# A change to a kernel

A Trainium2 kernel in raw Bass for eight cores. Each change is traced through the code before it is run; then its result is given, and at the end why.

## The inputs

From the reference program:

~~~python
D_MODEL = 1024
BATCH = 1
SEQ = 2048
DEPTH = 1
CHUNK = 64
Q_BLOCK = 128
CONV_WIDTH = 31
D_CONV = D_MODEL // 2
N_HEADS = 4
HEAD_DIM = 64
V_DIM = 2 * HEAD_DIM
D_ATTN = N_HEADS * V_DIM
D_QK = N_HEADS * 2 * HEAD_DIM
N_BRANCH = 2
EPS = 1e-6
IN_GROUPS = (2 * D_CONV, D_CONV, D_QK, D_QK, D_ATTN, D_ATTN, N_BRANCH * D_MODEL)
D_IN = 2 * D_CONV + D_CONV + 2 * D_QK + 2 * D_ATTN + N_BRANCH * D_MODEL
kernel_name = "hybrid_conformer_conv_diff_attn_gated_block"
_drawn_inputs = setup_inputs
def setup_inputs(seed: int = 0) -> dict:
    key = jax.random.key(seed)
    ks = jax.random.split(key, 17)
    n = jax.random.normal
    L = DEPTH
    return {
        "x": n(ks[0], (BATCH, SEQ, D_MODEL), jnp.float32),
        "w_in": n(ks[1], (L, D_MODEL, D_IN), jnp.float32) * D_MODEL ** -0.5,
        "conv_w": n(ks[2], (L, CONV_WIDTH, D_CONV), jnp.float32) * CONV_WIDTH ** -0.5,
        "conv_b": n(ks[3], (L, D_CONV), jnp.float32) * 0.01,
        "conv_ln_g": 1.0 + 0.05 * n(ks[4], (L, D_CONV), jnp.float32),
        "conv_ln_b": 0.01 * n(ks[5], (L, D_CONV), jnp.float32),
        "w_conv_proj": n(ks[6], (L, D_CONV, D_MODEL), jnp.float32) * D_CONV ** -0.5,
        "lambda_q1": 0.1 * n(ks[7], (L, HEAD_DIM), jnp.float32),
        "lambda_k1": 0.1 * n(ks[8], (L, HEAD_DIM), jnp.float32),
        "lambda_q2": 0.1 * n(ks[9], (L, HEAD_DIM), jnp.float32),
        "lambda_k2": 0.1 * n(ks[10], (L, HEAD_DIM), jnp.float32),
        "subln_g": 1.0 + 0.05 * n(ks[11], (L, V_DIM), jnp.float32),
        "w_attn_proj": n(ks[12], (L, D_ATTN, D_MODEL), jnp.float32) * D_ATTN ** -0.5,
        "w_out": n(ks[13], (L, D_MODEL, D_MODEL), jnp.float32) * D_MODEL ** -0.5,
        "norm_pre_g": 1.0 + 0.05 * n(ks[14], (L, D_MODEL), jnp.float32),
        "norm_post_g": 1.0 + 0.05 * n(ks[15], (L, D_MODEL), jnp.float32),
    }
def setup_inputs(seed=0):
    import zlib
    import numpy as np
    out = dict(_drawn_inputs(seed))
    spreads = {}
    factors = {'conv_b': 7.372,
     'conv_ln_b': 8.0,
     'lambda_k1': 21.696,
     'lambda_q2': 21.562,
     'lambda_k2': 40.224,
     'lambda_q1': 8.0}
    for name, (base, spread) in spreads.items():
        noise = np.random.default_rng([zlib.crc32(name.encode()), seed]).standard_normal(out[name].shape)
        drawn = base * np.exp(spread * noise) if base else spread * noise
        out[name] = __import__('jax').numpy.asarray(drawn.astype(out[name].dtype))
    for name, factor in factors.items():
        out[name] = (out[name] * factor).astype(out[name].dtype)
    return out
~~~

## The kernel

This version passes the check below. Parts that the changes do not touch are left out, as marked.

~~~python
import numpy as np
import concourse.bass as bass
from concourse import mybir
F32 = mybir.dt.float32
F32R = mybir.dt.float32r
ALU = mybir.AluOpType
ACT = mybir.ActivationFunctionType
CORES = 8
P = 128
SEQ = 2048
D_MODEL = 1024
D_CONV = 512
N_HEADS = 4
HEAD_DIM = 64
MAPS = 2
CHUNK = 64
TAPS = 31
PAD = TAPS - 1
# ... lines 19 to 21 left out
BANK = 512
BANKS = 8
KD = D_MODEL // P
CT = D_CONV // P
TILES = SEQ // P
OWN = 2
SEG = P + PAD
OWN_T = OWN * SEG
HALO_TILES = -(-OWN_T // P)
HALO_ROWS = -(-OWN_T // HALO_TILES)
STEPS = OWN * N_HEADS
Q_SCALE = HEAD_DIM ** -0.5
A_IN, B_IN, KEY, VALUE, Z_CONV, QUERY, Z_ATTN, GATE0, GATE1, GATE2, GATE3, CONV_OUT = range(12)
GROUPS = 12
CHUNKS = 4
CHUNK_COLS = 1024
LATE_CHUNKS = 4 + KD
GROUP_COLUMN = {A_IN: 0, B_IN: 512, Z_CONV: 1024, QUERY: 1536, KEY: 2048, VALUE: 2560, Z_ATTN: 3072,
                GATE0: 3584, GATE1: 4096, GATE2: 4608, GATE3: 5120}
# ... lines 41 to 46 stand in the diff
def step_tile(s):
    return STEP_ORDER[s][0]
def step_head(s):
    return STEP_ORDER[s][1]
def last_step(tile):
    return max(s for s in range(STEPS) if step_tile(s) == tile)
def key_blocks(s):
    return (step_tile(s) + 1) * SEQ // OWN // BANK
PAIR = 2
def pieces(s):
    return [(b, m) for b in range(key_blocks(s) // PAIR) for m in range(MAPS)]
FRONT = {2: 2, 3: 2, 4: 2, 5: 1, 6: 2, 7: 2}
TURNED = 2
COPIES_BETWEEN = (4, 5)
SEAM = TILES - 2
def map_parts(s):
    return sum(key_blocks(before) // PAIR for before in range(s + 1))
def scores_of(s):
    return [("s", s, *piece) for piece in pieces(s)] if s < STEPS else []
FIRST = [(("a", 0), 0), (("a", 1), 1), (("a", 2), 2), (("a", 3), 3), (("ssq",), 7), (("b", 0), 4), (("b", 1), 5),
         (("rstd",), 7), (("b", 2), 6), (("b", 3), 7)]
def middle_jobs():
    def tokens(t):
        return [("k", t), ("v", t), ("k_t", t)]
    def own(kind):
        return [(kind, i) for i in range(OWN)]
    jobs = [("zc", c) for c in range(CT)] + tokens(0) + own("q")
    jobs += tokens(1) + own("za") + own("g0")
    jobs += tokens(2) + own("g1") + own("g2")
    jobs += tokens(3) + own("g3")
    jobs += tokens(4) + tokens(5) + own("conv_t")
    jobs += tokens(6) + own("conv_back")
# ... lines 79 to 132 left out
class Memory:
    def __init__(self, nc):
        self.nc = nc
        self.base = (nc.sbuf_base + 63) // 64 * 64
    def at(self, name, offset, shape, dtype=F32):
        return self.nc.alloc_sbuf_tensor_at(name, shape, dtype, offset=self.base + offset)
KB = 1024
def build(nc, dram):
    from contextlib import ExitStack
    with ExitStack() as ctx:
        program(nc, ctx, dram)
def program(nc, ctx, dram):
    mem = Memory(nc)
    place = [0]
    def fixed(name, shape, dtype=F32):
        size = int(np.prod(shape[1:])) * 4
        tensor = mem.at(name, place[0], shape, dtype)
        place[0] += (size + 31) // 32 * 32
        return tensor
# ... lines 152 to 163 stand in the diff
    ln_rstd = fixed("ln_rstd", [P, OWN])
    halo_mean = fixed("halo_mean", [P, HALO_TILES])
    halo_rstd = fixed("halo_rstd", [P, HALO_TILES])
    own_mean = fixed("own_mean", [P, OWN])
    own_rstd = fixed("own_rstd", [P, OWN])
    ssq = fixed("ssq", [P, TILES])
    mean_sq = fixed("mean_sq", [P, TILES])
    rstd = fixed("rstd", [P, TILES])
    value_scale = fixed("value_scale", [P, TILES])
    minus_half = fixed("minus_half", [P, 4])
    lam = fixed("lam", [P, 10])
    row_max = fixed("row_max", [P, 2, 2, MAPS])
    neg_max = fixed("neg_max", [P, 2, MAPS])
    row_sum = fixed("row_sum", [P, STEPS, MAPS])
    coef = fixed("coef", [P, STEPS, 2])
    o_ssq = fixed("o_ssq", [P, STEPS])
    o_eps = fixed("o_eps", [P, STEPS])
    o_var = fixed("o_var", [P, STEPS])
    o_rstd = fixed("o_rstd", [P, STEPS])
# ... lines 183 to 192 left out
    own_hi = fixed("own_hi", [P, KD, OWN_T], F32R)
    own_lo = fixed("own_lo", [P, KD, OWN_T], F32R)
# ... lines 195 to 202 left out
    q_twice = mem.at("q_twice", ro + 18 * KB, [P, 2, MAPS, 2, HEAD_DIM])
# ... lines 204 to 208 left out
    assert mem.base + r0 + 64 * KB <= nc.sbuf_usable_end, (mem.base + r0 + 64 * KB, nc.sbuf_usable_end)
    keys = mem.at("keys", r1, [P, N_HEADS, MAPS, SEQ], F32R)
    values_at = r1 + 64 * KB
    values = mem.at("values", values_at, [P, TILES, D_CONV])
    kv_hi = [mem.at(f"kv_hi{n}", r0 + 32 * KB * n, [P, KD, BANK], F32R) for n in range(2)]
    kv_lo = [mem.at(f"kv_lo{n}", r0 + 32 * KB * n + 16 * KB, [P, KD, BANK], F32R) for n in range(2)]
    kv_raw = [mem.at(f"kv_raw{n}", r0 + 32 * KB * n + 16 * KB, [P, KD, BANK]) for n in range(2)]
    strip = [r1 + 8 * KB * n for n in range(2 * N_HEADS)]
    ring_at = [(strip[2 * u] + 4 * KB, strip[2 * u + 1] + 4 * KB) for u in range(4)] + [(extra_at, extra_at + 4 * KB)]
    w_hi = [mem.at(f"w_hi{u}", at[0], [P, CHUNK_COLS], F32R) for u, at in enumerate(ring_at)]
    w_lo = [mem.at(f"w_lo{u}", at[1], [P, CHUNK_COLS], F32R) for u, at in enumerate(ring_at)]
    w_raw = [mem.at(f"w_raw{u}", at[1], [P, CHUNK_COLS]) for u, at in enumerate(ring_at)]
    b_hi = [mem.at(f"b_hi{u}", strip[2 * u], [P, CHUNK_COLS], F32R) for u in range(CHUNKS)]
    b_lo = [mem.at(f"b_lo{u}", strip[2 * u + 1], [P, CHUNK_COLS], F32R) for u in range(CHUNKS)]
    b_raw = [mem.at(f"b_raw{u}", strip[2 * u + 1], [P, CHUNK_COLS]) for u in range(CHUNKS)]
    x_hi = [mem.at(f"x_hi{u}", rx + 8 * KB * u, [P, KD, P], F32R) for u in range(2)]
    x_lo = [mem.at(f"x_lo{u}", rx + 8 * KB * u + 4 * KB, [P, KD, P], F32R) for u in range(2)]
    x_raw = [mem.at(f"x_raw{u}", rx + 8 * KB * u + 4 * KB, [P, KD, P]) for u in range(2)]
# ... lines 227 to 234 stand in the diff
    gate_out_at = values_at + 12 * KB
    gate_piece = mem.at("gate_piece", gate_out_at, [P, OWN, BANK])
    place[0] = values_at + 16 * KB
    conv_in = fixed("conv_in", [P, CT, OWN_T])
    ln_rows = mem.at("ln_rows", values_at + 16 * KB, [P, OWN, D_CONV])
    conv_out_at = place[0]
    conv_out = fixed("conv_out", [P, CT, OWN * P])
    conv_lo = mem.at("conv_lo", conv_out_at, [P, CT, OWN * P], F32R)
    z_conv_at = place[0]
    z_conv = fixed("z_conv", [P, CT, OWN * P])
    conv_hi = mem.at("conv_hi", z_conv_at, [P, CT, OWN * P], F32R)
    rstd_cols = fixed("rstd_cols", [P, OWN_T])
    summed = fixed("summed", [P, HALO_TILES * HALO_ROWS])
    assert place[0] <= r0
    late_raw_at = [extra_at, extra_at + 4 * KB, rx + 8 * KB, rx + 12 * KB]
    late_raw = [mem.at(f"late_raw{u}", at, [P, CHUNK_COLS]) for u, at in enumerate(late_raw_at)]
    scores = mem.at("scores", r0, [P, 2, MAPS, SEQ])
    probs, probs_t = [], []
# ... lines 253 to 258 left out
    late_hi = [mem.at(f"late_hi{n}", at, [P, 2, D_MODEL], F32R) for n, at in enumerate(late_at)]
    late_lo = [mem.at(f"late_lo{n}", at + 8 * KB, [P, 2, D_MODEL], F32R) for n, at in enumerate(late_at)]
    attn_hi = mem.at("attn_hi", rx, [P, OWN, CT, P], F32R)
    attn_lo = mem.at("attn_lo", rx + 4 * KB, [P, OWN, CT, P], F32R)
    mixed_at = [q_parts_at, values_at + 24 * KB]
    mixed = [mem.at(f"mixed{i}", at, [P, D_MODEL]) for i, at in enumerate(mixed_at)]
    gate_back = mem.at("gate_back", distance_at, [P, OWN, D_MODEL])
    conv_back = mem.at("conv_back", r0 + 32 * KB, [P, OWN, D_MODEL])
    x_own = mem.at("x_own", values_at, [P, OWN, D_MODEL])
    post_g = mem.at("post_g", q_raw_at, [P, D_MODEL])
    mixed_parts_at = [r0 + 48 * KB, values_at + 8 * KB]
    mixed_hi = [mem.at(f"mixed_hi{i}", at, [P, KD, P], F32R) for i, at in enumerate(mixed_parts_at)]
    mixed_lo = [mem.at(f"mixed_lo{i}", at + 4 * KB, [P, KD, P], F32R) for i, at in enumerate(mixed_parts_at)]
    gained = mem.at("gained", values_at + 16 * KB, [P, OWN, D_MODEL])
    squares = mem.at("squares", late_raw_at[2], [P, OWN, 2, BANK])
    banks = ctx.enter_context(nc.psum_tensor("banks", [P, BANKS, BANK], F32))
    def sem(name):
        return ctx.enter_context(nc.semaphore(name))
    filled = [sem(f"filled{b}") for b in range(BANKS)]
# ... lines 278 to 284 stand in the diff
    w_loaded = [sem(f"w_loaded{u}") for u in range(RING)]
    w_hi_ready, w_lo_ready, w_used = sem("w_hi_ready"), sem("w_lo_ready"), sem("w_used")
    b_loaded = [sem(f"b_loaded{j}") for j in range(CHUNKS)]
    b_hi_ready, b_lo_ready = sem("b_hi_ready"), sem("b_lo_ready")
    kv_loaded = [[sem(f"kv_loaded{n}{j}") for j in range(CHUNKS)] for n in range(2)]
    kv_hi_ready = [sem(f"kv_hi_ready{n}") for n in range(2)]
    kv_lo_ready = [sem(f"kv_lo_ready{n}") for n in range(2)]
    rows_loaded = [sem("rows_loaded_early"), sem("rows_loaded_late0"), sem("rows_loaded_late1")]
    own_mean_ready, own_rstd_ready, diag_ready = sem("own_mean_ready"), sem("own_rstd_ready"), sem("diag_ready")
    ssq_ready, mean_sq_ready = sem("ssq_ready"), sem("mean_sq_ready")
    rstd_ready, value_scale_ready = sem("rstd_ready"), sem("value_scale_ready")
    b_sigmoid, conv_in_ready, conv_step, z_silu = sem("b_sigmoid"), sem("conv_in_ready"), sem("conv_step"), sem("z_silu")
    ln_step, ln_var_ready, ln_rstd_ready = sem("ln_step"), sem("ln_var_ready"), sem("ln_rstd_ready")
    conv_act, conv_hi_ready, conv_lo_ready = sem("conv_act"), sem("conv_hi_ready"), sem("conv_lo_ready")
    sub_gain_set, attn_gate_set = sem("sub_gain_set"), sem("attn_gate_set")
    gate_spilled = [sem(f"gate_spilled{n}") for n in range(4)]
    gate_c_loaded, conv_spilled = sem("gate_c_loaded"), sem("conv_spilled")
    lam_step, lam_exp = sem("lam_step"), sem("lam_exp")
    x_loaded = [sem("x_loaded0"), sem("x_loaded1")]
# ... lines 304 to 327 left out
        engine.wait_ge(drained[b], count)
    def drains(job):
        return drained[PLACE[job][0]]
    def wait_late_split(engine, chunk):
        mine = late_by_vector(chunk)
        engine.wait_ge(late_lo_vector if mine else late_lo_pool,
                       len([c for c in range(chunk + 1) if late_by_vector(c) == mine]))
    def wait_used(engine, n):
        group, j = STREAM[n // CHUNKS], n % CHUNKS
        if j == CHUNKS - 1:
            wait_filled(engine, LAST_JOB[group])
        else:
            engine.wait_ge(w_used, (CHUNKS - 1) * (n // CHUNKS) + j + 1)
    def own_cols(i):
        return slice(i * SEG + PAD, (i + 1) * SEG)
    def rows_slot(t):
        return 0 if t < EARLY_ROWS else 1 + (t - EARLY_ROWS) % 2
    def rows_tile(t):
        return rows_early if t < EARLY_ROWS else rows_late[(t - EARLY_ROWS) % 2]
# ... lines 347 to 362 stand in the diff
                if n >= RING:
                    wait_used(sp, n - RING)
                sp.dma_start(w_raw[n % RING][:, :], dram["w_early"][CHUNKS * group + j, :, :])\
                    .then_inc(w_loaded[n % RING], 16)
        def load_b(j):
            sp.dma_start(b_raw[j][:, :], dram["w_early"][CHUNKS * B_IN + j, :, :]).then_inc(b_loaded[j], 16)
        def load_kv(n, j):
            sp.dma_start(kv_raw[n][:, 2 * j:2 * j + 2, :].rearrange("p k c -> p (k c)"),
                         dram["w_early"][CHUNKS * (KEY, VALUE)[n] + j, :, :]).then_inc(kv_loaded[n][j], 16)
        def load_x(t):
            if t == 1:
                wait_filled(sp, ("rstd",))
                sp.wait_ge(lam_step, 2)
            elif t >= 2:
                wait_filled(sp, ("v", t - 2))
            sp.dma_start(x_raw[t % 2][:, :, :].rearrange("p k c -> p (k c)"), dram["x_cols"][t, :, :])\
                .then_inc(x_loaded[t % 2], 16)
        def load_rows(t):
            if t == 0:
                sp.wait_ge(summed_step, 2 * CHUNKS - 1)
                sp.wait_ge(own_lo_ready, KD)
            elif t < EARLY_ROWS:
                sp.wait_ge(ssq_ready, t)
            elif t < EARLY_ROWS + 2:
                wait_filled(sp, ("g3", OWN - 1))
            else:
                sp.wait_ge(ssq_ready, t - 1)
            sp.dma_start(rows_tile(t)[:, :], dram["x_rows"][t, :, :]).then_inc(rows_loaded[rows_slot(t)], 16)
        def spill_gates(n):
# ... lines 392 to 404 stand in the diff
            load_kv(0, j)
        load_rows(0)
        for j in range(CHUNKS):
            load_kv(1, j)
        load_x(1)
        load_rows(1)
        load_stream(QUERY)
        load_x(2)
        load_rows(2)
        load_stream(Z_ATTN)
        load_stream(GATE0, (0,))
        load_x(3)
        load_rows(3)
        load_stream(GATE0, (1, 2, 3))
        load_stream(GATE1)
        spill_gates(0)
        load_stream(GATE2, (0,))
        load_x(4)
        load_rows(4)
# ... lines 424 to 434 left out
        for n in range(2):
            sp.wait_ge(gate_spilled[n], 16)
            sp.dma_start(gate_c[:, :, n * BANK:(n + 1) * BANK], dram["gate_spill"][n]).then_inc(gate_c_loaded, 16)
        for t in range(6, TILES):
# ... lines 439 to 441 left out
            if t == 10:
# ... lines 443 to 445 left out
                sp.dma_start(dram["conv_spill"], gate_c[:, :, :]).then_inc(conv_spilled, 16)
        def load_late(n):
# ... lines 448 to 453 left out
            sp.dma_start(late_raw[n % LATE_SLOTS][:, :], dram["w_late"][n, :, :])\
# ... lines 455 to 458 left out
        sp.dma_start(post_g[:, :], dram["norm_post"].to_broadcast((P, D_MODEL))).then_inc(post_g_loaded, 16)
        for job in scores_of(STEPS - 1):
            wait_drained(sp, job)
        for n in range(2):
            sp.wait_ge(gate_spilled[2 + n], 16)
            sp.dma_start(gate_back[:, :, n * BANK:(n + 1) * BANK], dram["gate_spill"][2 + n])\
# ... lines 465 to 467 left out
        sp.dma_start(conv_back[:, :, :], dram["conv_spill"]).then_inc(conv_back_loaded, 16)
# ... lines 469 to 473 left out
        sp.dma_start(x_own[:, :, :], dram["own_rows"].rearrange("i p d -> p i d")).then_inc(x_own_loaded, 16)
        for i in range(OWN):
            for half in range(2):
                sp.wait_ge(y_ready, 2 * i + half + 1)
                cols = slice(half * BANK, (half + 1) * BANK)
                sp.dma_start(dram["y"][i, :, cols], gained[:, i, cols]).then_inc(y_stored, 16)
        sp.wait_ge(y_stored, 16 * OWN * 2)
    @block.scalar
    def _(act):
        def split_own(k):
            act.wait_ge(first_own_loaded if k == 0 else own_loaded[k // 2], 16)
            nc.scalar.activation(own_hi[:, k, :], own_raw[:, k, :], ACT.Copy, scale=norm_g[:, k:k + 1])\
                .then_inc(own_hi_ready, 1)
        def square_own(j):
            if j >= 2:
                act.wait_ge(summed_step, 2 * (j - 2) + 1)
            nc.scalar.activation(squared[j % 2][:, :, :], own_raw[:, 2 * j:2 * j + 2, :], ACT.Square)\
                .then_inc(squared_ready, 1)
        def split_first(k):
            part = slice(k * BANK, (k + 1) * BANK)
            act.wait_ge((first_w_loaded, w_loaded[0])[k], 16)
            nc.scalar.copy(w_hi[0][:, part], w_raw[0][:, part]).then_inc((first_w_hi, w_hi_ready)[k], 1)
# ... lines 496 to 500 left out
        def split_b(j):
            act.wait_ge(b_loaded[j], 16)
            nc.scalar.copy(b_hi[j][:, :], b_raw[j][:, :]).then_inc(b_hi_ready, 1)
        def split_kv(n, j):
            act.wait_ge(kv_loaded[n][j], 16)
            for k in (2 * j, 2 * j + 1):
                nc.scalar.activation(kv_hi[n][:, k, :], kv_raw[n][:, k, :], ACT.Copy, scale=norm_g[:, k:k + 1])\
                    .then_inc(kv_hi_ready[n], 1)
        def split_x(t):
            act.wait_ge(x_loaded[t % 2], 16 * (t // 2 + 1))
            nc.scalar.copy(x_hi[t % 2][:, :, :], x_raw[t % 2][:, :, :]).then_inc(x_hi_ready, 1)
        def measure(t):
            turn = t + 1 if t < EARLY_ROWS else (t - EARLY_ROWS) // 2 + 1
            act.wait_ge(rows_loaded[rows_slot(t)], 16 * turn)
            nc.scalar.activation(rows_tile(t)[:, :], rows_tile(t)[:, :], ACT.Square, accum_out=ssq[:, t:t + 1])\
                .then_inc(ssq_ready, 1)
        def project_out(job, i, out, func):
            wait_filled(act, job)
            nc.scalar.activation(out, bank(job), func, scale=own_rstd[:, i:i + 1]).then_inc(drains(job), 1)
        def gates_out(n):
            if n >= 1:
                act.wait_ge(gate_spilled[n - 1], 16)
            for i in range(OWN):
                project_out((f"g{n}", i), i, gate_piece[:, i, :], ACT.Sigmoid)
        def sigmoid_b(c):
# ... lines 526 to 532 stand in the diff
                for c in range(CT):
                    done = nc.scalar.activation(conv_out[:, c, i * P:(i + 1) * P], bank(job)[:, c * P:(c + 1) * P],
                                                ACT.Silu, bias=ln_bias[:, c:c + 1], scale=ln_gain[:, c:c + 1])
                done.then_inc(drains(job), 1)
        def scale_keys(t):
            wait_filled(act, ("k", t))
            act.wait_ge(rstd_ready, t + 1)
            if t >= 2:
                wait_filled(act, ("k_t", t - 2))
            nc.scalar.activation(k_rows[:, t % 2, :], bank(("k", t)), ACT.Copy,
                                 scale=rstd[:, t:t + 1]).then_inc(drains(("k", t)), 1)
        def split_keys(t):
            wait_filled(act, ("k_t", t))
            turned = bank(("k_t", t)).rearrange("p (h c) -> p h c", h=N_HEADS)
# ... lines 547 to 561 stand in the diff
        square_own(0)
        for j in range(1, CHUNKS):
            split_own(2 * j)
            split_own(2 * j + 1)
            split_w(A_IN, (j,))
            square_own(j)
        for j in range(CHUNKS):
            split_b(j)
        act.wait_ge(lam_step, 2)
        for j in range(2):
            nc.scalar.activation(lam[:, 2 + j:3 + j], lam[:, j:j + 1], ACT.Exp).then_inc(lam_exp, 1)
        split_w(Z_CONV, (0, 1))
        wait_filled(act, ("rstd",))
        nc.scalar.copy(rstd_cols[:, :], bank(("rstd",))[:, 0:OWN_T]).then_inc(drains(("rstd",)), 1)
        split_w(Z_CONV, (2, 3))
        split_x(0)
        split_kv(0, 0)
        split_kv(0, 1)
        split_kv(0, 2)
# ... lines 581 to 590 left out
        for c in range(CT):
# ... lines 592 to 727 left out
        for n in LATE_IN_STEP[STEPS + 1]:
            split_late(n)
        split_mixed(0)
        for n in LATE_IN_STEP[STEPS + 2]:
            split_late(n)
        measure_out(STEPS - 1)
        split_attention(1)
        square_rows(0, 0)
        split_mixed(1)
        square_rows(0, 1)
        for half in range(2):
            square_rows(1, half)
    @block.gpsimd
    def _(pool):
        nc.gpsimd.memset(ones[:, :], 1.0).then_inc(const_set, 1)
        nc.gpsimd.memset(summed[:, OWN_T:], 0.0).then_inc(const_set, 1)
        nc.gpsimd.memset(minus_half[:, :], -0.5)
        nc.gpsimd.memset(ident[:, :], 0.0).then_inc(const_set, 1)
# ... lines 746 to 752 stand in the diff
        nc.gpsimd.tensor_tensor(halo_rstd[0:HALO_ROWS, :], halo_mean[0:HALO_ROWS, :],
                                minus_half[0:HALO_ROWS, 0:HALO_TILES], ALU.pow).then_inc(own_rstd_ready, 1)
        pool.wait_ge(const_set, 4)
        pool.wait_ge(own_rstd_ready, 1)
        for j in range(HALO_TILES):
            nc.gpsimd.tensor_scalar(diag[0:HALO_ROWS, j, :], ident[0:HALO_ROWS, 0:HALO_ROWS],
                                    halo_rstd[0:HALO_ROWS, j:j + 1], 1.0, ALU.mult, ALU.mult).then_inc(diag_ready, 1)
        nc.gpsimd.tensor_tensor(own_rstd[:, :], own_mean[:, :], minus_half[:, 0:OWN], ALU.pow)\
            .then_inc(own_rstd_ready, 1)
        def make_rstd(t):
            pool.wait_ge(ssq_ready, t + 1)
            nc.gpsimd.tensor_scalar(mean_sq[:, t:t + 1], ssq[:, t:t + 1], 1.0 / D_MODEL, EPS, ALU.mult, ALU.add)\
                .then_inc(mean_sq_ready, 1)
            pool.wait_ge(mean_sq_ready, t + 1)
            nc.gpsimd.tensor_tensor(rstd[:, t:t + 1], mean_sq[:, t:t + 1], minus_half[:, 0:1], ALU.pow)\
                .then_inc(rstd_ready, 1)
            if t == 0:
                pool.wait_ge(lam_step, 9)
# ... lines 771 to 783 left out
        nc.gpsimd.tensor_tensor(rows, rows, sub_gain[:, :].unsqueeze(1).broadcast_to([P, OWN * N_HEADS, P]),
# ... lines 785 to 809 left out
        def double_query(s):
# ... lines 811 to 815 left out
            for m in range(MAPS):
                done = nc.gpsimd.tensor_scalar(q_twice[:, s % 2, m, :, :],
                                               rows[:, m, :].unsqueeze(1).broadcast_to([P, 2, HEAD_DIM]),
# ... lines 819 to 841 left out
    def _(dve):
# ... lines 843 to 849 left out
        def split_own(k):
            dve.wait_ge(own_hi_ready, k + 1)
            nc.vector.scalar_tensor_tensor(out=own_lo[:, k, :], in0=own_raw[:, k, :], scalar=norm_g[:, k:k + 1],
                                           in1=own_hi[:, k, :].bitcast(F32), op0=ALU.mult, op1=ALU.subtract)\
                .then_inc(own_lo_ready, 1)
        def add_squares(j):
            dve.wait_ge(squared_ready, j + 1)
            pair = squared[j % 2]
            if j == 0:
                nc.vector.tensor_tensor(summed[:, 0:OWN_T], pair[:, 0, :], pair[:, 1, :], ALU.add).then_inc(summed_step, 1)
# ... lines 860 to 862 left out
            nc.vector.tensor_tensor(summed[:, 0:OWN_T], summed[:, 0:OWN_T], pair[:, 0, :], ALU.add)\
                .then_inc(summed_step, 1)
        def split_b(j):
            dve.wait_ge(b_hi_ready, j + 1)
            subtract_high(b_lo[j][:, :], b_raw[j][:, :], b_hi[j][:, :], b_lo_ready)
        def split_kv(n, j):
            for k in (2 * j, 2 * j + 1):
                dve.wait_ge(kv_hi_ready[n], k + 1)
                nc.vector.scalar_tensor_tensor(out=kv_lo[n][:, k, :], in0=kv_raw[n][:, k, :], scalar=norm_g[:, k:k + 1],
# ... lines 872 to 876 left out
        def drain_a(c):
            wait_filled(dve, ("a", c))
            nc.vector.tensor_tensor(conv_in[:, c, :], bank(("a", c))[:, 0:OWN_T], rstd_cols[:, :], ALU.mult)\
                .then_inc(drains(("a", c)), 1)
        def drain_b(c):
# ... lines 882 to 884 left out
            nc.vector.tensor_tensor(b_rows[:, c % 2, :], bank(("b", c))[:, 0:OWN_T], rstd_cols[:, :], ALU.mult)\
# ... lines 886 to 898 left out
        def conv_taps(first, end):
            for tap in range(first, end):
                for c in range(CT):
                    src = conv_in[:, c, :].rearrange("p (i n) -> p i n", i=OWN)[:, :, tap:tap + P]
                    dst = conv_out[:, c, :].rearrange("p (i n) -> p i n", i=OWN)
                    if tap == 0:
                        dve.wait_ge(conv_in_ready, c + 1)
                        nc.vector.tensor_scalar(dst, src, taps[:, c, 0:1], conv_bias[:, c:c + 1], ALU.mult, ALU.add)\
                            .then_inc(conv_step, 1)
                        continue
                    dve.wait_ge(conv_step, CT * (tap - 1) + c + 1)
                    nc.vector.scalar_tensor_tensor(out=dst, in0=src, scalar=taps[:, c, tap:tap + 1], in1=dst,
# ... lines 911 to 934 left out
        def gate_conv(i, half):
            job = ("yc", i, half)
            cols = slice(half * BANK, (half + 1) * BANK)
# ... lines 938 to 941 left out
        def split_keys(t):
# ... lines 943 to 945 left out
            for m in range(MAPS):
                high = slice(m * HEAD_DIM, (m + 1) * HEAD_DIM)
                low = slice((1 - m) * HEAD_DIM, (2 - m) * HEAD_DIM)
# ... lines 949 to 981 left out
        def subtract_maps(s):
# ... lines 983 to 985 left out
            for b in range(key_blocks(s) // PAIR):
                part = slice(b * PAIR * BANK, (b + 1) * PAIR * BANK)
                nc.vector.scalar_tensor_tensor(out=probs[s][:, part], in0=scores[:, s % 2, 1, part],
                                               scalar=coef[:, s, 1:2], in1=scores[:, s % 2, 0, part],
                                               op0=ALU.mult, op1=ALU.add).then_inc(probs_ready, 1)
        def gate_out(s):
            job = ("pv", s)
            i, cols = step_tile(s), slice(step_head(s) * P, (step_head(s) + 1) * P)
# ... lines 994 to 1009 left out
        def mix(i, half):
            job = ("ya", i, half)
            cols = slice(half * BANK, (half + 1) * BANK)
# ... lines 1013 to 1018 left out
        def apply_gain(i, half):
            job = ("out", i, half)
            cols = slice(half * BANK, (half + 1) * BANK)
# ... lines 1022 to 1024 left out
        def finish_rows(i):
# ... lines 1026 to 1034 left out
            for half in range(2):
                cols = slice(half * BANK, (half + 1) * BANK)
# ... lines 1037 to 1040 left out
        def set_distance(b):
            part = distance[:, b * BANK:(b + 1) * BANK]
# ... lines 1043 to 1046 left out
                dve.wait_ge(masks_step, done)
            nc.vector.tensor_scalar(masks[:, :], part, position[:, 1:2], MASKED, ALU.is_ge, ALU.mult)\
                .then_inc(masks_step, 1)
            dve.wait_ge(masks_step, done + 1)
            nc.vector.tensor_scalar(part, part, position[:, 0:1], None, ALU.subtract).then_inc(masks_step, 1)
            dve.wait_ge(masks_step, done + 2)
            nc.vector.scalar_tensor_tensor(out=part, in0=part, scalar=-1.0, in1=part, op0=ALU.mult, op1=ALU.min)\
                .then_inc(masks_step, 1)
            dve.wait_ge(masks_step, done + 3)
            nc.vector.tensor_tensor(part, part, masks[:, :], ALU.add).then_inc(masks_step, 1)
        def split_mixed(i):
            for g in range(2):
                dve.wait_ge(mixed_hi_ready, 2 * i + g + 1)
                part = slice(4 * g, 4 * (g + 1))
                subtract_high(mixed_lo[i][:, part, :].rearrange("p k c -> p (k c)"), bank(("m_t", i, g)),
                              mixed_hi[i][:, part, :].rearrange("p k c -> p (k c)"), drains(("m_t", i, g)))
        for j in range(CHUNKS):
            split_own(2 * j)
# ... lines 1065 to 1077 stand in the diff
                                ALU.mult, ALU.add).then_inc(own_mean_ready, 1)
        done = nc.vector.tensor_scalar(own_mean[:, :], sums[:, HALO_TILES:HALO_TILES + OWN], 1.0 / D_MODEL, EPS,
                                       ALU.mult, ALU.add)
        done.then_inc(own_mean_ready, 1)
        dve.wait_ge(own_mean_ready, 2)
        nc.vector.engine_nop().then_inc(drains(("ssq",)), 1)
        dve.wait_ge(lam_exp, 2)
        nc.vector.tensor_tensor(lam[:, 4:5], lam[:, 3:4], lam[:, 2:3], ALU.subtract).then_inc(lam_step, 1)
        dve.wait_ge(lam_step, 3)
        nc.vector.tensor_scalar(lam[:, 5:6], lam[:, 4:5], -LAMBDA_INIT, None, ALU.add).then_inc(lam_step, 1)
        dve.wait_ge(lam_step, 4)
        nc.vector.tensor_scalar(lam[:, 6:7], lam[:, 5:6], -1.0, 1.0, ALU.mult, ALU.max).then_inc(lam_step, 1)
        dve.wait_ge(lam_step, 5)
        nc.vector.tensor_tensor(lam[:, 7:8], lam[:, 6:7], lam[:, 5:6], ALU.max).then_inc(lam_step, 1)
        dve.wait_ge(lam_step, 6)
        nc.vector.reciprocal(lam[:, 8:9], lam[:, 7:8]).then_inc(lam_step, 1)
        dve.wait_ge(lam_step, 7)
        nc.vector.tensor_scalar(lam[:, 9:10], lam[:, 8:9], lam[:, 8:9], EPS, ALU.mult, ALU.mult).then_inc(lam_step, 1)
        dve.wait_ge(lam_step, 8)
# ... lines 1097 to 1099 left out
        for c in range(CT):
# ... lines 1101 to 1119 left out
        for c in range(CT):
            drain_z(c)
        neg_lambda = lam[:, 5:6]
        conv_taps(0, 2)
# ... lines 1124 to 1128 left out
        conv_taps(2, 6)
        split_x(2)
        conv_taps(6, 9)
        split_w(Z_ATTN, (0, 1))
        conv_taps(9, 10)
        split_w(Z_ATTN, (2, 3))
        conv_taps(10, 12)
        split_w(GATE0, (0,))
        conv_taps(12, 13)
# ... lines 1138 to 1142 left out
        conv_taps(13, 15)
        split_w(GATE0, (3,))
        split_w(GATE1, (0,))
        conv_taps(15, 17)
        split_w(GATE1, (1,))
        conv_taps(17, 18)
        split_w(GATE1, (2, 3))
        conv_taps(18, 20)
        split_w(GATE2, (0,))
        conv_taps(20, 21)
# ... lines 1153 to 1156 left out
        conv_taps(21, 22)
        split_w(GATE2, (2,))
        conv_taps(22, 24)
        split_w(GATE2, (3,))
        split_w(GATE3, (0,))
        conv_taps(24, 26)
        split_w(GATE3, (1,))
        split_w(GATE3, (2, 3))
        conv_taps(26, 28)
# ... lines 1166 to 1170 left out
        conv_taps(28, 31)
# ... lines 1172 to 1260 left out
    def _(pe):
# ... lines 1262 to 1272 left out
        def three(out, high, low, w_high, w_low, first, last):
            for part, (a, w) in enumerate(((high, w_high), (low, w_high), (high, w_low))):
                done = nc.tensor.matmul(out, a, w, start=first and part == 0, stop=last and part == 2)
# ... lines 1276 to 1278 left out
        def channels(slot, k, c):
            cols = slice((k % 2) * BANK + c * P, (k % 2) * BANK + (c + 1) * P)
            return w_hi[slot][:, cols], w_lo[slot][:, cols]
        outs = [claim(("a", c))[:, 0:OWN_T] for c in range(CT)]
        for j in range(CHUNKS):
            pair = (2 * j, 2 * j + 1)
            for part in range(3):
                for k in pair:
                    if part == 0:
# ... lines 1288 to 1292 left out
                    elif part == 1:
# ... lines 1294 to 1296 left out
                    for c in range(CT):
                        wh, wl = channels(stream_at(A_IN, j) % RING, k, c)
                        last = k == KD - 1 and part == 2
                        done = nc.tensor.matmul(outs[c], wl if part == 2 else wh,
                                                own_lo[:, k, :] if part == 1 else own_hi[:, k, :],
                                                start=k == 0 and part == 0, stop=last)
# ... lines 1303 to 1306 left out
        def sum_squares():
# ... lines 1308 to 1313 left out
            for i in range(OWN):
                done = nc.tensor.matmul(out[:, HALO_TILES + i:HALO_TILES + i + 1], summed[:, own_cols(i)], ones[:, 0:1],
# ... lines 1316 to 1324 left out
        for c in range(CT):
            out = claim(("b", c))
            for k in range(KD):
                pe.wait_ge(b_lo_ready, k // 2 + 1)
                cols = slice((k % 2) * BANK + c * P, (k % 2) * BANK + (c + 1) * P)
                done = three(out[:, 0:OWN_T], b_hi[k // 2][:, cols], b_lo[k // 2][:, cols],
                             own_hi[:, k, :], own_lo[:, k, :], k == 0, k == KD - 1)
# ... lines 1332 to 1339 left out
        def token_rows(kind, t):
# ... lines 1341 to 1343 left out
            for k in range(KD):
                pe.wait_ge(kv_lo_ready[n], k + 1)
                done = three(out, x_hi[t % 2][:, k, :], x_lo[t % 2][:, k, :], kv_hi[n][:, k, :], kv_lo[n][:, k, :],
                             k == 0, k == KD - 1)
# ... lines 1348 to 1356 left out
        def own_channels(kind, group):
            outs = [claim((kind, c)) for c in range(CT)]
            for j in range(CHUNKS):
                wait_w(group, j)
                for c in range(CT):
                    for k in (2 * j, 2 * j + 1):
                        own = [part[:, k, :].rearrange("p (i n) -> p i n", i=OWN)[:, :, PAD:SEG]
                               for part in (own_hi, own_lo)]
                        done = three(outs[c][:, 0:OWN * P].rearrange("p (i n) -> p i n", i=OWN),
                                     *channels(stream_at(group, j) % RING, k, c), *own, k == 0, k == KD - 1)
# ... lines 1367 to 1370 left out
        def own_rows(kind, group):
            outs = [claim((kind, i)) for i in range(OWN)]
            for j in range(CHUNKS):
                wait_w(group, j)
                slot = stream_at(group, j) % RING
                for i in range(OWN):
                    for k in (2 * j, 2 * j + 1):
                        cols = slice((k % 2) * BANK, (k % 2 + 1) * BANK)
                        done = three(outs[i], own_hi[:, k, own_cols(i)], own_lo[:, k, own_cols(i)],
                                     w_hi[slot][:, cols], w_lo[slot][:, cols], k == 0, k == KD - 1)
# ... lines 1381 to 1384 left out
        def conv_out_rows():
            pe.wait_ge(conv_lo_ready, 1)
            for i in range(OWN):
                for half in range(2):
                    out = claim(("yc", i, half))
                    for c in range(CT):
                        wait_w(CONV_OUT, c)
                        slot = stream_at(CONV_OUT, c) % RING
                        cols = slice(half * BANK, (half + 1) * BANK)
                        own = slice(i * P, (i + 1) * P)
                        done = three(out, conv_hi[:, c, own], conv_lo[:, c, own], w_hi[slot][:, cols],
                                     w_lo[slot][:, cols], c == 0, c == CT - 1)
# ... lines 1397 to 1410 left out
        pe.wait_ge(conv_step, TAPS * CT)
        for i in range(OWN):
            turn(("conv_t", i), [conv_out[:, c, i * P:(i + 1) * P] for c in range(CT)])
        tokens(6)
        for i in range(OWN):
            wait_drained(pe, ("conv_t", i))
            turn(("conv_back", i), [ln_rows[:, i, c * P:(c + 1) * P] for c in range(CT)])
# ... lines 1418 to 1424 left out
        def score(s, b, m):
# ... lines 1426 to 1430 left out
            for half in range(PAIR):
                block = PAIR * b + half
                for part in range(2):
                    done = nc.tensor.matmul(out[:, half * BANK:(half + 1) * BANK], q_parts[:, s % 2, m, part, :],
                                            keys[:, step_head(s), m, block * BANK:(block + 1) * BANK],
                                            start=part == 0, stop=part == 1)
# ... lines 1437 to 1458 left out
        def late(n, half):
            cols = slice(half * BANK, (half + 1) * BANK)
# ... lines 1461 to 1473 left out
        def project_mixed(i, half, k_tiles):
            job = ("out", i, half)
            out = claim(job) if k_tiles[0] == 0 else bank(job)
            for k in k_tiles:
# ... lines 1478 to 1480 left out
                done = three(out, mixed_hi[i][:, k, :], mixed_lo[i][:, k, :], *late(CHUNKS + k, half),
                             k == 0, k == KD - 1)
            if k_tiles[-1] == KD - 1:
# ... lines 1484 to 1515 left out
        project_mixed(0, 0, range(KD))
# ... lines 1517 to 1520 left out
        project_mixed(0, 1, range(2, KD // 2))
        turn_mixed(1)
        project_mixed(0, 1, range(KD // 2, KD))
        for half in range(2):
            project_mixed(1, half, range(KD))
def kernel(x, w_in, conv_w, conv_b, conv_ln_g, conv_ln_b, w_conv_proj, lambda_q1, lambda_k1, lambda_q2,
           lambda_k2, subln_g, w_attn_proj, w_out, norm_pre_g, norm_post_g):
    import concourse.bacc as bacc
    from concourse.bass_utils import run_bass_kernel_spmd
    def columns(w):
        return np.ascontiguousarray(w[0].reshape(-1, P).T)
    def chunked(w):
        if w.shape[1] == BANK:
            w = w.reshape(CHUNKS, 2, P, BANK).transpose(0, 2, 1, 3)
        return w.reshape(-1, P, CHUNK_COLS)
    early = []
    for group in range(GROUPS):
        if group == CONV_OUT:
            early.append(chunked(w_conv_proj[0]))
        else:
            early.append(chunked(w_in[0][:, GROUP_COLUMN[group]:GROUP_COLUMN[group] + BANK]))
    rows = np.ascontiguousarray(x[0])
    shared = {
        "w_early": np.ascontiguousarray(np.concatenate(early)),
# ... lines 1545 to 1559 stand in the diff
        firsts = [P * (core + CORES * i) for i in range(OWN)]
# ... lines 1561 to 1571 stand in the diff
    dram["y"] = nc.dram_tensor("y", (OWN, P, D_MODEL), F32, kind="ExternalOutput").ap()
    dram["gate_spill"] = nc.dram_tensor("gate_spill", (4, P, OWN, BANK), F32, kind="Internal").ap()
    dram["conv_spill"] = nc.dram_tensor("conv_spill", (P, OWN, D_MODEL), F32, kind="Internal").ap()
    build(nc, dram)
    results = run_bass_kernel_spmd(nc, in_maps, core_ids=list(range(CORES))).results
    tiles = np.concatenate([np.stack([results[core]["y"][i] for core in range(CORES)]) for i in range(OWN)])
    return tiles.reshape(1, SEQ, D_MODEL)
~~~

## The check

Each version is built for the chip and then run in the instruction-level simulator with its race detector on. The run must end, and the outputs must be finite and agree with the reference within bounds. A version can fail by a data race, a semaphore race, a deadlock, NaN or inf, wrong values, a read of memory that it has not written, or a refusal by the build. The simulator fills memory that was never written with NaN and refuses most reads of bytes that still belong to an earlier tile.

## Change 1, to the kernel above

~~~diff
--- before.py
+++ after.py
@@ -41,6 +41,7 @@
 STREAM = (A_IN, Z_CONV, QUERY, Z_ATTN, GATE0, GATE1, GATE2, GATE3, CONV_OUT)
 RING = 5
 EARLY_ROWS = 5
+SMALL = CT * (TAPS + 3) + 2
 def slope(head):
     return 2.0 ** (-8.0 * (head + 1) / N_HEADS)
 STEP_ORDER = ((0, 0), (0, 1), (1, 0), (1, 1), (0, 2), (0, 3), (1, 2), (1, 3))
@@ -152,12 +153,10 @@
     ident = fixed("ident", [P, P])
     ones = fixed("ones", [P, P])
     sub_gain = fixed("sub_gain", [P, P])
-    taps = fixed("taps", [P, CT, TAPS])
-    norm_g = fixed("norm_g", [P, KD])
-    position = fixed("position", [P, 2])
-    conv_bias = fixed("conv_bias", [P, CT])
-    ln_gain = fixed("ln_gain", [P, CT])
-    ln_bias = fixed("ln_bias", [P, CT])
+    small = fixed("small", [P, SMALL])
+    taps = small[:, 0:CT * TAPS].rearrange("p (c t) -> p c t", c=CT)
+    conv_bias, ln_gain, ln_bias = (small[:, CT * (TAPS + n):CT * (TAPS + n + 1)] for n in range(3))
+    position = small[:, SMALL - 2:SMALL]
     ln_stats = fixed("ln_stats", [P, OWN, 6])
     ln_moments = fixed("ln_moments", [P, OWN, 2])
     ln_var = fixed("ln_var", [P, OWN])
@@ -227,8 +226,10 @@
     lam_in = mem.at("lam_in", rx + 8 * KB, [P, 4, HEAD_DIM])
     lam_prod = mem.at("lam_prod", rx + 9 * KB, [P, 2, HEAD_DIM])
     diag = mem.at("diag", rx + 10 * KB, [P, HALO_TILES, HALO_ROWS])
-    own_raw = mem.at("own_raw", values_at, [P, KD, OWN_T])
-    squared_at = values_at + KD * OWN_T * 4
+    norm_g = mem.at("norm_g", values_at, [P, KD])
+    own_first = mem.at("own_first", values_at, [P, KD + OWN_T])
+    own_raw = mem.at("own_raw", values_at + 4 * KD, [P, KD, OWN_T])
+    squared_at = values_at + 4 * KD * (OWN_T + 1)
     squared = [mem.at(f"squared{u}", squared_at + 2 * OWN_T * 4 * u, [P, 2, OWN_T]) for u in range(2)]
     b_rows = mem.at("b_rows", values_at + 4 * KB, [P, 2, OWN_T])
     rows_early = mem.at("rows_early", values_at + 8 * KB, [P, D_MODEL])
@@ -278,7 +279,6 @@
     drained = [sem(f"drained{b}") for b in range(BANKS)]
     const_loaded, const_set, masks_step = sem("const_loaded"), sem("const_set"), sem("masks_step")
     own_loaded = [sem(f"own_loaded{j}") for j in range(CHUNKS)]
-    gain_loaded = sem("gain_loaded")
     own_hi_ready, own_lo_ready = sem("own_hi_ready"), sem("own_lo_ready")
     squared_ready, summed_step = sem("squared_ready"), sem("summed_step")
     first_own_loaded, first_w_loaded, first_w_hi = sem("first_own_loaded"), sem("first_w_loaded"), sem("first_w_hi")
@@ -347,16 +347,15 @@
     block = ctx.enter_context(nc.Block())
     @block.sync
     def _(sp):
-        def load_own(j):
-            part = slice(2 * j, 2 * j + 2)
-            sp.dma_start(own_raw[:, part, :], dram["own_cols"][:, part, :]).then_inc(own_loaded[j], 16)
         def load_first():
             for k in range(2):
                 part = slice(k * BANK, (k + 1) * BANK)
-                sp.dma_start(own_raw[:, k, :], dram["own_cols"][:, k, :])\
-                    .then_inc((first_own_loaded, own_loaded[0])[k], 16)
                 sp.dma_start(w_raw[0][:, part], dram["w_early"][CHUNKS * A_IN, :, part])\
                     .then_inc((first_w_loaded, w_loaded[0])[k], 16)
+        def load_constants():
+            sp.dma_start(lam_in[:, :, :], dram["lambdas"].to_broadcast((P, 4, HEAD_DIM))).then_inc(const_loaded, 16)
+            sp.dma_start(small[:, :], dram["small"]).then_inc(const_loaded, 16)
+            sp.dma_start(sub_gain[:, :], dram["sub_gain"].to_broadcast((P, P))).then_inc(const_loaded, 16)
         def load_stream(group, chunks=range(CHUNKS)):
             for j in chunks:
                 n = stream_at(group, j)
@@ -392,13 +391,12 @@
             for i in range(OWN):
                 wait_drained(sp, (f"g{n}", i))
             sp.dma_start(dram["gate_spill"][n], gate_piece[:, :, :]).then_inc(gate_spilled[n], 16)
-        sp.dma_start(norm_g[:, :], dram["norm_pre"]).then_inc(gain_loaded, 16)
         load_first()
         for j in range(1, CHUNKS):
-            load_own(j)
             load_stream(A_IN, (j,))
         for j in range(CHUNKS):
             load_b(j)
+        load_constants()
         load_stream(Z_CONV)
         load_x(0)
         for j in range(CHUNKS):
@@ -526,7 +524,7 @@
             wait_drained(act, ("b", c))
             nc.scalar.activation(b_rows[:, c % 2, :], b_rows[:, c % 2, :], ACT.Sigmoid).then_inc(b_sigmoid, 1)
         def conv_swish():
-            act.wait_ge(const_loaded, 16 * 7)
+            act.wait_ge(const_loaded, 16 * 3)
             for i in range(OWN):
                 job = ("conv_back", i)
                 wait_filled(act, job)
@@ -547,15 +545,13 @@
             for m in range(MAPS):
                 rows = slice(m * HEAD_DIM, (m + 1) * HEAD_DIM)
                 nc.scalar.copy(keys[rows, :, m, t * P:(t + 1) * P], turned[rows, :, :]).then_inc(k_hi_ready, 1)
-        for dst, src in ((lam_in[:, :, :], dram["lambdas"].to_broadcast((P, 4, HEAD_DIM))),
-                         (taps[:, :, :], dram["conv_taps"]),
-                         (conv_bias[:, :], dram["conv_bias"]), (ln_gain[:, :], dram["ln_gain"]),
-                         (ln_bias[:, :], dram["ln_bias"]), (position[:, :], dram["position"]),
-                         (sub_gain[:, :], dram["sub_gain"].to_broadcast((P, P)))):
-            act.dma_start(dst, src).then_inc(const_loaded, 16)
+        act.dma_start(own_first[:, :], dram["own_first"]).then_inc(first_own_loaded, 16)
+        act.dma_start(own_raw[:, 1, :], dram["own_cols"][:, 1, :]).then_inc(own_loaded[0], 16)
+        for j in range(1, CHUNKS):
+            part = slice(2 * j, 2 * j + 2)
+            act.dma_start(own_raw[:, part, :], dram["own_cols"][:, part, :]).then_inc(own_loaded[j], 16)
         act.wait_ge(const_set, 1)
         nc.scalar.activation(coef[:, 0, :], ones[:, 0:2], ACT.Copy)
-        act.wait_ge(gain_loaded, 16)
         for k in range(2):
             split_own(k)
             split_first(k)
@@ -746,7 +742,7 @@
         pool.wait_ge(const_set, 3)
         nc.gpsimd.affine_select(out=ident[:, :], in_=ident[:, :], compare_op=ALU.not_equal, fill=1.0,
                                 base=0, pattern=[[-1, P]], channel_multiplier=1).then_inc(const_set, 1)
-        pool.wait_ge(const_loaded, 16 * 7)
+        pool.wait_ge(const_loaded, 16 * 3)
         nc.gpsimd.tensor_scalar(sub_gain[:, :], sub_gain[:, :], 1.0 - LAMBDA_INIT, 1.0, ALU.mult, ALU.mult)\
             .then_inc(sub_gain_set, 1)
         pool.wait_ge(own_mean_ready, 2)
@@ -1065,13 +1061,13 @@
             split_own(2 * j + 1)
             split_w(A_IN, (j,))
             add_squares(j)
-        dve.wait_ge(const_loaded, 16 * 7)
+        for j in range(CHUNKS):
+            split_b(j)
+        dve.wait_ge(const_loaded, 16 * 3)
         for j in range(2):
             nc.vector.tensor_tensor_reduce(out=lam_prod[:, j, :], in0=lam_in[:, 2 * j, :], in1=lam_in[:, 2 * j + 1, :],
                                            scale=1.0, scalar=0.0, op0=ALU.mult, op1=ALU.add,
                                            accum_out=lam[:, j:j + 1]).then_inc(lam_step, 1)
-        for j in range(CHUNKS):
-            split_b(j)
         wait_filled(dve, ("ssq",))
         sums = bank(("ssq",))
         nc.vector.tensor_scalar(halo_mean[0:HALO_ROWS, :], sums[0:HALO_ROWS, 0:HALO_TILES], 1.0 / D_MODEL, EPS,
@@ -1545,15 +1541,11 @@
         "w_late": np.ascontiguousarray(np.concatenate([chunked(w_attn_proj[0]), chunked(w_out[0])])),
         "x_rows": rows.reshape(TILES, P, D_MODEL),
         "x_cols": np.ascontiguousarray(rows.reshape(TILES, P, KD, P).transpose(0, 3, 2, 1)).reshape(TILES, P, D_MODEL),
-        "norm_pre": columns(norm_pre_g),
         "norm_post": np.ascontiguousarray(norm_post_g),
-        "conv_taps": np.ascontiguousarray(conv_w[0].T.reshape(CT, P, TAPS).transpose(1, 0, 2)),
-        "conv_bias": columns(conv_b),
-        "ln_gain": columns(conv_ln_g),
-        "ln_bias": columns(conv_ln_b),
         "sub_gain": np.ascontiguousarray(subln_g),
         "lambdas": np.ascontiguousarray(np.stack([lambda_q1[0], lambda_k1[0], lambda_q2[0], lambda_k2[0]])[None]),
     }
+    taps = np.ascontiguousarray(conv_w[0].T.reshape(CT, P, TAPS).transpose(1, 0, 2)).reshape(P, CT * TAPS)
     padded = np.concatenate([np.zeros((PAD, D_MODEL), rows.dtype), rows])
     in_maps = []
     for core in range(CORES):
@@ -1561,11 +1553,15 @@
         own = np.concatenate([padded[first:first + SEG] for first in firsts])
         token = np.arange(P) + firsts[-1]
         chunk_end = (token // CHUNK + 1) * CHUNK
+        own_cols = np.ascontiguousarray(own.reshape(OWN_T, KD, P).transpose(2, 1, 0))
+        position = np.stack([token, chunk_end], axis=1).astype(np.float32)
         in_maps.append({
             **shared,
-            "own_cols": np.ascontiguousarray(own.reshape(OWN_T, KD, P).transpose(2, 1, 0)),
+            "own_cols": own_cols,
+            "own_first": np.ascontiguousarray(np.concatenate([columns(norm_pre_g), own_cols[:, 0, :]], axis=1)),
+            "small": np.ascontiguousarray(np.concatenate([taps, columns(conv_b), columns(conv_ln_g),
+                                                          columns(conv_ln_b), position], axis=1)),
             "own_rows": np.ascontiguousarray(np.stack([rows[first:first + P] for first in firsts])),
-            "position": np.ascontiguousarray(np.stack([token, chunk_end], axis=1).astype(np.float32)),
         })
     nc = bacc.Bacc("TRN2", target_bir_lowering=False, num_devices=CORES, dynamic_dma_scratch_size=2048)
     dram = {name: nc.dram_tensor(name, a.shape, F32, kind="ExternalInput").ap() for name, a in in_maps[0].items()}
~~~

### Trace

1. The diff, hunk by hunk.
 - A constant `SMALL = CT * (TAPS + 3) + 2`.
 - `taps`, `conv_bias`, `ln_gain`, `ln_bias`, `position` become slices of one tensor `small`; `norm_g` leaves the fixed area.
 - `norm_g` and a new `own_first` go to `values_at`; `own_raw` and `squared` move up 32 bytes.
 - The semaphore `gain_loaded` disappears.
 - On SP, the own-column loads go; `load_constants` is added with three DMAs on `const_loaded`, issued after `load_b`.
 - `conv_swish`, Pool and Vector wait for `16 * 3` instead of `16 * 7`.
 - The Scalar queue now issues `own_first`, `own_raw[:, 1, :]` and the three pairs; its wait on `gain_loaded` goes.
 - Vector does `split_b` before the lambda products.
 - The host packs `own_first` and `small`; five DRAM inputs go.

2. Layout of `small`. `CT` is 4 and `TAPS` 31, so `SMALL` is 4*34+2 = 138. `taps` takes columns 0 to 123, `conv_bias` 124 to 127, `ln_gain` 128 to 131, `ln_bias` 132 to 135, and `position` 136 to 137. The host concatenates `taps` (124), `columns(conv_b)` (4), `columns(conv_ln_g)` (4), `columns(conv_ln_b)` (4), `position` (2), in that order, 138 in all. The flattened order is (c, t), and the view is `"p (c t) -> p c t"`. The uses `taps[:, c, tap:tap + 1]` and `position[:, 1:2]` index an access pattern instead of a tensor, a form the kernel uses elsewhere after `rearrange`. Each is still a [P, 1] scalar at a 4-byte boundary, and each takes its partitions from dim 0. Space: the old fixed tensors took 512+32+32+32*3 = 672 bytes, the new one 576, so the area shrinks.

3. Layout at `values_at`. `own_first` is [128, 8+316]: bytes 0 to 31 are `norm_g`, bytes 32 to 1295 are `own_raw[:, 0, :]`, since `own_raw` starts at `values_at + 4 * KD` = +32. The host row is `columns(norm_pre_g)` (8 columns) followed by `own_cols[:, 0, :]` (316), which matches. `own_raw` ends at 32+8*1264 = 10144, and `squared_at` is 4*8*317 = 10144. `squared[1]` ends at 10144+2*2528 = 15200, below `conv_in` at 16384.

4. Who writes `norm_g` before its first read? The first reader is `split_own(0)` on Scalar, behind `act.wait_ge(first_own_loaded if k == 0 else own_loaded[k // 2], 16)`. The DMA into `own_first` is the sole increment of `first_own_loaded`. All later Scalar reads come after that wait in one stream. Vector reads `norm_g` behind `own_hi_ready >= k + 1`, which Scalar increments only after that wait. The removed `gain_loaded` wait is therefore replaced.

5. Is `norm_g` overwritten while still needed? It now sits in the first 32 bytes of `values[:, 0, :]`, and `split_kv` on both engines reads it well after the own phase. The other tenants of the early region are `b_rows` at +4096 to +6623, `rows_early` at +8192, `gate_piece` at +12288: none reaches bytes 0 to 31. The write of value tile 0 needs the bank of `("v", 0)`, whose matmuls stand behind `pe.wait_ge(kv_lo_ready[n], k + 1)` for k up to 7. So kv_lo_ready[1] has reached 8, meaning all Vector reads for VALUE are finished, and each of those followed the Scalar read through `kv_hi_ready[n]`. KEY is different: must its splits also be over? Vector's own order and the job order, tokens giving k before v, put `kv_lo_ready[0] >= 8` before the ("k", 0) fill, ahead of ("v", 0) in the matmul stream. TensorE matmuls complete in program order according to the Trainium skill's TensorE page. The copy-out instruction of ("v", 0) is not printed, but its data dependency needs that bank filled. The suspicion closes there.

6. The 32-byte shift of `own_raw` and `squared` against their successors. `b_rows` covers `own_raw` parts 3 to 5 in part (part 5 is 6352 to 7615). Those parts are read by `square_own` and `split_own`; Vector's stream has passed `add_squares(3)` and all `split_own` calls before `drain_b`. `load_rows(0)` waits `summed_step >= 7` and `own_lo_ready >= 8`, which end every read of `squared` and `own_raw`. Unaffected.

7. The own-column semaphores. `own_loaded[0]` gets 16 from `own_raw[:, 1, :]`; `split_own(1)` waits it. Pair j=1 fills parts 2 and 3 with `own_loaded[1]`, and j=3 fills 6 and 7 with `own_loaded[3]`. One DMA per semaphore, so no foreign increment can satisfy a wait. `square_own(0)` follows both splits.

8. `const_loaded`. Three DMAs, 48 in total; every printed wait asks for 48, so partial counts from several DMAs cannot pass early. The DMA page of the Trainium skill says only the full count means landed, and 48 is the full count. `lam_in` sits at rx+8 KB, 1024 bytes; `lam_prod` at +9 KB and `diag` at +10 KB do not touch it. The later tenant `x_hi[1]` is behind `load_x(1)`, which waits `lam_step >= 2`, after the products.

9. Can the new order block? SP issues chunks n = 0 to 3 (all below `RING` 5), four `b` loads and three constants with no wait; the first wait is n = 5 in Z_CONV. Scalar's five DMAs wait for nothing. Scalar does its `split_b` calls, then waits `lam_step >= 2`; Vector does its `split_b` behind `b_hi_ready`, then waits 48, then makes `lam_step` 2. Scalar's `split_b` waits only `b_loaded`, so there is no cycle. Pool waits 48, then `own_mean_ready >= 2`, which Vector supplies after the ("ssq",) fill; that fill needs only the squares. Pool's in-place scaling of `sub_gain` follows the full 48.

10. Readers of `small`. Vector's `conv_taps` and later uses of `position` come after its wait for 48; Scalar's `conv_swish` has its own. Names: `dram` is built from `in_maps[0]`, which now holds `small` and `own_first`, and no printed line still names `norm_pre`, `conv_taps` as an input or `gain_loaded`.

11. Weighing: no count, address or order fails. The riskiest access is the late read of `norm_g` in `split_kv(1, j)` from bytes that value tile 0 will take; `pe.wait_ge(kv_lo_ready[n], k + 1)` closes it. Unprinted placements leave a small doubt. The forecast is a pass.

Verdict before the run: it passes the check (chance of passing: 90 in 100).

### Result

The version read memory that it had not written, or went out of bounds.

~~~text
RuntimeError: Attempt to read data for sbuf tensor own_raw_137 (id: 94) accessed memory that's potentially conflicting with
  - own_first_136 (line 139, 
~~~

## Trying a fix

The simulator refused a read through `own_raw_137` (id 94) of bytes that belong to `own_first_136`. The printed 139 is given with `own_first_136`, and the text is cut there. The change set this off with `act.dma_start(own_first[:, :], dram["own_first"])`. That DMA writes bytes 0 to 1295 at `values_at` under the name `own_first`. `split_own(0)` on Scalar then reads bytes 32 to 1295 as `own_raw[:, 0, :]`, a separate allocation that never wrote them. Waiting on `first_own_loaded` orders the read but does not change the owner. `norm_g`, bytes 0 to 31, has the same slip in both engines' `split_own` and `split_kv`. The repair must give writer and readers one allocation while keeping the packed DMA. Declaring one tensor of `KD * (OWN_T + 1)` columns and taking all three names as views does so at the declaration alone; `small` already has this form.

~~~diff
--- before.py
+++ after.py
@@ -227,7 +227,8 @@
     lam_prod = mem.at("lam_prod", rx + 9 * KB, [P, 2, HEAD_DIM])
     diag = mem.at("diag", rx + 10 * KB, [P, HALO_TILES, HALO_ROWS])
-    norm_g = mem.at("norm_g", values_at, [P, KD])
-    own_first = mem.at("own_first", values_at, [P, KD + OWN_T])
-    own_raw = mem.at("own_raw", values_at + 4 * KD, [P, KD, OWN_T])
+    own_in = mem.at("own_in", values_at, [P, KD * (OWN_T + 1)])
+    norm_g = own_in[:, 0:KD]
+    own_first = own_in[:, 0:KD + OWN_T]
+    own_raw = own_in[:, KD:KD * (OWN_T + 1)].rearrange("p (k n) -> p k n", k=KD)
     squared_at = values_at + 4 * KD * (OWN_T + 1)
     squared = [mem.at(f"squared{u}", squared_at + 2 * OWN_T * 4 * u, [P, 2, OWN_T]) for u in range(2)]
~~~

Every read now names the allocation its DMA wrote. The tensor ends at 8 * 317 * 4 = 10144 bytes, exactly `squared_at`, so no address moves. The new risk is that `b_rows` and `rows_early` overwrite other bytes of `own_in` before the last `norm_g` reads. Ownership appears to go by bytes: `gate_piece` overlaps `values` in the same way while value tile 0 stays live. A second fault in the moved loads remains possible, but their waits recount correctly. Chance of passing: 88 in 100.

The patched version passed the check.

The run confirms that one allocation behind the three names satisfies the simulator, and that overwriting other bytes of `own_in` leaves the late `norm_g` reads accepted. The patch only quiets the check: instructions, addresses, data and waits stay as they were in the failing version. It gives up neither the packed DMA nor any overlap. The patched version was not run on a chip, and no other printed place needs mending.

## Why change 1 failed

The check's own text holds the rule: most reads of bytes that still belong to an earlier tile are refused, whatever the waits. Before the change, separate DMAs wrote `own_raw[:, 0, :]` and the fixed `norm_g` under the names that the readers use. By the code, the packed DMA lands the right bytes and the semaphore's full count orders the read; a chip would likely be unharmed (not run).

The trace in hindsight. Step 3 computed the overlap exactly and took matching addresses as sufficient. Step 4 asked who writes `norm_g` before its first read and answered with "The DMA into `own_first`", a different tensor; it tested time and bytes but not the name. The contrast stood in the same diff: `small` is one tensor with slices, the form that the patched version uses.

Step 6 reaches a right conclusion but says too little. `rows_early` at 8192 to 12287 overlaps parts 6 and 7 of `own_raw` as well as `squared`, and the waits of `load_rows(0)` end Vector's reads directly but Scalar's only through `own_hi_ready` and `squared_ready`. Step 11 ranked the late `norm_g` reads as riskiest and passed over the first read. Step 1 also miscounts: six DRAM inputs go, not five (`norm_pre`, `conv_taps`, `conv_bias`, `ln_gain`, `ln_bias` and `position`), which has no bearing on the failure. Step 9 says that the ("ssq",) fill "needs only the squares"; in the printed TensorE code it also comes behind the A_IN matmuls, which need the splits of the own columns and of A_IN. Those do not wait for the constants, so its finding of no cycle there stands.

To carry over. When a change loads several buffers with one DMA, check that every reader uses a slice of the tensor that the DMA writes; most reads through a second allocation, of bytes written under the first, are refused by this simulator even when bytes and waits agree.
